# A change to a kernel

A Trainium2 kernel in raw Bass. Each change is traced through the code before it is run; then its result is given, and at the end why.

## The inputs

From the reference program:

~~~python
D_MODEL = 2048
BATCH = 1
SEQ = 256
DEPTH = 1
HEAD_DIM = 128
ATTN_WIDTH = D_MODEL // 2
N_ATTN_HEADS = ATTN_WIDTH // HEAD_DIM
CONV_WIDTH = D_MODEL - ATTN_WIDTH
CONV_GROUPS = CONV_WIDTH // HEAD_DIM
CONV_KERNEL = 31
ROT_DIM = HEAD_DIM // 4
ROPE_THETA = 500000.0
MOBA_BLOCK = 256
MOBA_TOPK = 3
Q_CHUNK = 32
D_FF = 4 * D_MODEL
FFN_CONV_KERNEL = 3
IN_COLS = 3 * ATTN_WIDTH + 2 * CONV_WIDTH
EPS = 1e-5
kernel_name = "hymba_moba_conformer_convffn"
_drawn_inputs = setup_inputs
def setup_inputs(seed: int = 0) -> dict:
    key = jax.random.key(seed)
    ks = jax.random.split(key, 16)
    f32 = jnp.float32
    nrm = lambda k, shape, s: jax.random.normal(k, shape, f32) * s
    return {
        "x": nrm(ks[0], (BATCH, SEQ, D_MODEL), 1.0),
        "norm_mix_g": 1.0 + nrm(ks[1], (DEPTH, D_MODEL), 0.02),
        "w_in": nrm(ks[2], (DEPTH, D_MODEL, IN_COLS), D_MODEL ** -0.5),
        "attn_out_g": 1.0 + nrm(ks[3], (DEPTH, ATTN_WIDTH), 0.02),
        "conv_dw_w": nrm(ks[4], (DEPTH, CONV_KERNEL, CONV_WIDTH), CONV_KERNEL ** -0.5),
        "conv_dw_b": nrm(ks[5], (DEPTH, CONV_WIDTH), 0.02),
        "conv_ln_g": 1.0 + nrm(ks[6], (DEPTH, CONV_WIDTH), 0.02),
        "conv_ln_b": nrm(ks[7], (DEPTH, CONV_WIDTH), 0.02),
        "w_out": nrm(ks[8], (DEPTH, D_MODEL, D_MODEL), D_MODEL ** -0.5),
        "norm_ffn_g": 1.0 + nrm(ks[9], (DEPTH, D_MODEL), 0.02),
        "w_up": nrm(ks[10], (DEPTH, D_MODEL, 2 * D_FF), D_MODEL ** -0.5),
        "ffn_dw_w": nrm(ks[11], (DEPTH, FFN_CONV_KERNEL, 2 * D_FF), FFN_CONV_KERNEL ** -0.5),
        "ffn_dw_b": nrm(ks[12], (DEPTH, 2 * D_FF), 0.02),
        "w_down": nrm(ks[13], (DEPTH, D_FF, D_MODEL), D_FF ** -0.5),
        "norm_final_g": 1.0 + nrm(ks[14], (D_MODEL,), 0.02),
    }
def setup_inputs(seed=0):
    import zlib
    import numpy as np
    out = dict(_drawn_inputs(seed))
    spreads = {}
    factors = {'attn_out_g': 5.025,
     'conv_dw_b': 3.365,
     'conv_ln_g': 6.344,
     'conv_ln_b': 7.953,
     'norm_ffn_g': 4.559,
     'ffn_dw_b': 4.75,
     'norm_final_g': 2.778}
    for name, (base, spread) in spreads.items():
        noise = np.random.default_rng([zlib.crc32(name.encode()), seed]).standard_normal(out[name].shape)
        drawn = base * np.exp(spread * noise) if base else spread * noise
        out[name] = __import__('jax').numpy.asarray(drawn.astype(out[name].dtype))
    for name, factor in factors.items():
        out[name] = (out[name] * factor).astype(out[name].dtype)
    return out
~~~

## The kernel

This version passes the check below. Parts that the changes do not touch are left out, as marked.

~~~python
import concourse.bass as bass
from concourse import mybir
P = 128
D_MODEL = 2048
SEQ = 256
HEAD = 128
HEADS = 8
ROT = 32
D_FF = 8192
CONV_K = 31
EPS = 1e-5
NEG = -3.0e38
KC = D_MODEL // P
TT = SEQ // P
# ... lines 15 to 19 left out
CONV_TILES = 8
C_EARLY = 7
# ... lines 22 to 26 left out
S_FFN = S_OUT + 8
GROUPS = 8
GC = D_FF // P // GROUPS
# ... lines 30 to 32 left out
U_FFN = 2 * S_FFN
# ... lines 34 to 45 left out
def build(nc, x_t, params, rope, final_g, slabs, out):
# ... lines 47 to 56 left out
    MX = HX + KC * 512 * 4
    XT = MX + KC * 512 * 4
    X2 = XT + KC * SEQ * 4
    VV = X2 + TT * D_MODEL * 4
# ... lines 61 to 63 left out
    IDT = CS + 2 * SEQ * 4
    ONE = IDT + P * 4
    ROTM = ONE + P * 4
    COP = ROTM + ROT * 4
    SML = COP + 4 * SEQ * 4
# ... lines 69 to 74 left out
    xn = at("xn", MX, [P, KC, SEQ])
    x_gain = at("x_gain", X2, [P, KC, SEQ])
    MXB = MX + HEADS * 512 * 4
    odd_taps = at("odd_taps", MXB, [P, SEQ])
    nrm = at("nrm", MXB + 1024, [P, 4, SEQ])
    conv = at("conv", MXB + 8192, [P, CONV_TILES, SEQ])
# ... lines 81 to 88 left out
    x2 = at("x2", X2, [P, TT, D_MODEL])
    v_tok = at("v_tok", VV, [P, TT, 1024])
    swish = at("swish", VV, [P, CONV_TILES, SEQ])
    sq = at("sq", VV, [P, 4, SEQ])
    sq_sum = at("sq_sum", VV + 4096, [P, 4, SEQ])
# ... lines 94 to 97 left out
    ident = at("ident", IDT, [P, P])
    ones = at("ones", ONE, [P, P])
    rotm = at("rotm", ROTM, [ROT, ROT])
    right_half = at("right_half", COP, [P, 4, SEQ])
    small = at("small", SML, [P, 64])
# ... lines 103 to 108 left out
    act32 = at("act32", MXB + 4 * PADW * 4 + 5120, [P, 2, SEQ])
    g_row = at("g_row", XT, [P, D_MODEL])
    negmax, L, ms, t1, t2, f = (small[:, 2 * i:2 * i + 2] for i in range(6))
    mhalf = small[:, 16:18]
# ... lines 113 to 126 stand in the diff
    S = {n: nc.alloc_semaphore(n) for n in names}
    slab_loaded = [nc.alloc_semaphore(f"slab_loaded{i}") for i in range(RAWS)]
    x_loaded = [nc.alloc_semaphore(f"x_loaded{i}") for i in range(4)]
# ... lines 130 to 141 left out
    CONSTS = 8
    WARM = 14
    with nc.Block() as block:
        @block.sync
        def _(sp):
            nq = KC // 4
            sp.dma_start(par[:, :C_CW], params[:, :C_CW]).then_inc(S["gain_loaded"], 16)
            for q in range(4):
# ... lines 150 to 152 left out
                sp.dma_start(raw[:, q // 2, half], slabs[q // 2, :, half]).then_inc(half_loaded[q], 16)
            for s in range(2, RAWS):
                sp.dma_start(raw[:, s, :], slabs[s, :, :]).then_inc(slab_loaded[s], 16)
                if s == 2:
                    sp.dma_start(par[:, C_CW:], params[:, C_CW:]).then_inc(S["consts_loaded"], 16)
                    sp.dma_start(cs[:, :, :], rope).then_inc(S["consts_loaded"], 16)
            with sp.Fori(1, SLABS // RAWS) as i:
                for s in range(RAWS):
# ... lines 161 to 167 stand in the diff
                sp.wait_ge(S["final_dve" if half else "final_act"], tk + 1)
                sp.dma_start(out[tk * P:(tk + 1) * P, half * 1024:(half + 1) * 1024],
                             x2[:, tk, half * 1024:(half + 1) * 1024]).then_inc(out_stored[k], 16)
            for k in range(4):
                sp.wait_ge(out_stored[k], 16)
        @block.gpsimd
        def _(pool):
            c = [0]
            def link(ins):
                c[0] += 1
                ins.then_inc(S["consts_ready"], 1)
                pool.wait_ge(S["consts_ready"], c[0])
            nc.gpsimd.memset(ones[:, :], 1.0).then_inc(S["consts_ready"], 1)
            c[0] += 1
            link(nc.gpsimd.memset(ident[:, :], 0.0))
            link(nc.gpsimd.affine_select(out=ident[:, :], in_=ident[:, :], compare_op=ALU.not_equal, fill=1.0,
                                         base=0, pattern=[[-1, P]], channel_multiplier=1))
            link(nc.gpsimd.memset(rotm[:, :], 0.0))
            link(nc.gpsimd.affine_select(out=rotm[:, :], in_=rotm[:, :], compare_op=ALU.not_equal, fill=-1.0,
                                         base=-ROT // 2, pattern=[[-1, ROT]], channel_multiplier=1))
            link(nc.gpsimd.affine_select(out=rotm[:, :], in_=rotm[:, :], compare_op=ALU.not_equal, fill=1.0,
                                         base=ROT // 2, pattern=[[-1, ROT]], channel_multiplier=1))
# ... lines 190 to 198 stand in the diff
                nc.gpsimd.affine_select(out=mask[:, b * P:(b + 1) * P], in_=mask[:, b * P:(b + 1) * P],
                                        compare_op=ALU.is_ge, fill=NEG, base=0,
                                        pattern=[[-1, P]], channel_multiplier=1).then_inc(S["mask_ready"], 1)
            for h in range(HEADS):
                pool.wait_ge(S["pv_sq"], h + 1)
                nc.gpsimd.tensor_tensor(t2, L, L, ALU.mult).then_inc(S["pool_chain"], 1)
                pool.wait_ge(S["pool_chain"], 3 * h + 1)
                nc.gpsimd.tensor_scalar(t2, t2, EPS, None, ALU.mult).then_inc(S["pool_chain"], 1)
                pool.wait_ge(S["pool_chain"], 3 * h + 2)
# ... lines 208 to 213 stand in the diff
                    .then_inc(S["fin_pow"], 1)
        @block.scalar
        def _(a):
            nq = KC // 4
            def split_hi(u, slab_count=None, before=None):
                n = split_index(u)
                if slab_count is None:
                    slab_count, before = slab_due(u // 2), n - HIS + 1
                a.wait_ge(slab_loaded[(u // 2) % RAWS], slab_count)
                if n >= HIS:
                    a.wait_ge(S["hi_used"], before)
                    a.wait_ge(S["lo_ready"], before)
                nc.scalar.activation(hi_unit(u), raw_unit(u), ACT.Copy).then_inc(S["hi_ready"], 1)
            def copy_half(t, done, banks=U, of="unit_done"):
                a.wait_ge(S[of], done)
                nc.scalar.activation(right_half[:, t % 4, :], banks[t % 4][:, SEQ:], ACT.Copy)\
                    .then_inc(S["half_copied"], 1)
            def squares(q, n):
                if n >= 1:
                    a.wait_ge(S["sq_added"], n)
                nc.scalar.activation(sq[:, :, :], x_res[:, q * nq:(q + 1) * nq, :], ACT.Square)\
                    .then_inc(S["squared"], 1)
            def split_x(n):
                for q in range(4):
# ... lines 238 to 246 stand in the diff
                last.then_inc(S["xg_ready"], 1)
            a.wait_ge(S["gain_loaded"], 16)
            for q in range(4):
# ... lines 250 to 256 stand in the diff
            def copy_v(half, scales):
                a.wait_ge(S["unit_done"], 2 * (S_V + 2) if half else 2 * S_GLU)
# ... lines 259 to 266 stand in the diff
            def softmax_exp(h):
                a.wait_ge(S["max_ready"], h + 1)
                nc.scalar.activation(probs[:, 0:P], scores[:, 0:P], ACT.Exp, bias=negmax[:, 0:1],
# ... lines 270 to 272 left out
            def copy_pt(h):
                a.wait_ge(S["pt_done"], h + 1)
                nc.scalar.activation(probs_t[:, :], DB[1][:, 0:384], ACT.Copy).then_inc(S["pt_copied"], 1)
            def square_pv(h):
                a.wait_ge(S["pv_done"], h + 1)
                for i in range(TT):
                    last = nc.scalar.activation(probs[:, i * P:(i + 1) * P], DB[2][:, i * P:(i + 1) * P], ACT.Square,
                                                scale=float(HEAD) ** -0.5, accum_out=ms[:, i:i + 1])
                last.then_inc(S["pv_sq"], 1)
            def attn_scale(h):
                a.wait_ge(S["factor_ready"], h + 1)
                for i in range(TT):
                    nc.scalar.activation(attn[:, i * P:(i + 1) * P], DB[2][:, i * P:(i + 1) * P], ACT.Copy,
                                         scale=f[:, i:i + 1]).then_inc(S["an_ready"], 1)
            def attn_hi(h):
                a.wait_ge(S["at_done"], h + 1)
                nc.scalar.activation(mixed[:, h, 0:SEQ], DB[3][:, 0:SEQ], ACT.Copy, scale=col(C_ATT + h))\
                    .then_inc(S["ahi_ready"], 1)
# ... lines 291 to 318 left out
            def swish_half(i):
                a.wait_ge(S["y_ready"], i + 1)
                for c in range(4 * i, 4 * i + 4):
                    nc.scalar.activation(swish[:, c, :], conv[:, c, :], ACT.Silu, scale=col(C_LG + c),
                                         bias=col(C_LB + c)).then_inc(S["swish_ready"], 1)
                a.wait_ge(S["swish_ready"], 4 * (i + 1))
                if i == 0:
                    a.wait_ge(S["y_ready"], 2)
                nc.scalar.activation(mixed[:, HEADS + 4 * i:HEADS + 4 * i + 4, 0:SEQ],
                                     swish[:, 4 * i:4 * i + 4, :], ACT.Copy).then_inc(S["chi_ready"], 1)
            for n in range(7):
# ... lines 330 to 340 stand in the diff
                        nc.scalar.activation(swish[:, 4 * i:4 * i + 4, :], conv[:, 4 * i:4 * i + 4, :],
                                             ACT.Square).then_inc(S["csq_done"], 1)
# ... lines 343 to 350 stand in the diff
                    copy_half(TILES_IN + 4 * n + k, u + 2, U if n % 2 == 0 else DB)
                if n >= 4:
                    a.wait_ge(S["res_ready"], 4 * (n + 1))
                    squares(n - 4, n)
                    if n < 6:
                        times_gain(xn, n - 4, C_FFN)
            for k in range(4):
                a.wait_ge(S["res_ready"], 4 * 6 + k + 1)
                copy_half(TILES_IN + 4 * 7 + k, k + 1, DB, "last_tiles")
                c = 2 * nq + k
                ins = nc.scalar.activation(xn[:, c, :], x_res[:, c, :], ACT.Copy, scale=col(C_FFN + c))
            ins.then_inc(S["xg_ready"], 1)
            a.wait_ge(S["sq_added"], 7)
            for k in range(4):
# ... lines 365 to 379 stand in the diff
                    ahead = k + AHEAD
                    if not (last and ahead >= G_UNITS):
                        split_hi(U_FFN + ahead,
                                 g * (16 * G_SLABS // RAWS) + slab_due(S_FFN + ahead // 2),
                                 g * G_UNITS + (H_FFN + ahead - HIS + 1))
                    if last and k > 2 * GC and k % 2 == 0:
                        for tk in range(TT):
                            block_squares((k - 2 * GC) // 2 - 1, tk)
                    if k < 2 * GC:
                        copy_half(k, g * G_UNITS + (U_FFN + k + 1))
# ... lines 390 to 396 left out
            def block_squares(n, tk):
# ... lines 398 to 400 left out
                nc.scalar.activation(junk[:, :], x2[:, tk, n * 512:(n + 1) * 512], ACT.Square,
                                     scale=float(D_MODEL) ** -0.5,
# ... lines 403 to 406 left out
            for tk in range(TT):
                block_squares(3, tk)
                a.wait_ge(S["fin_pow"], tk + 1)
                nc.scalar.activation(x2[:, tk, 0:1024], x2[:, tk, 0:1024], ACT.Copy,
                                     scale=rs2[:, tk:tk + 1]).then_inc(S["final_act"], 1)
        @block.vector
        def _(v):
            chain = [0]
            def link(ins):
                chain[0] += 1
                ins.then_inc(S["dve_chain"], 1)
                v.wait_ge(S["dve_chain"], chain[0])
            def split_lo(u, ready=None):
                v.wait_ge(S["hi_ready"], split_index(u) + 1 if ready is None else ready)
                nc.vector.tensor_tensor(lo_unit(u), raw_unit(u), hi_unit(u).bitcast(f32), ALU.subtract)\
                    .then_inc(S["lo_ready"], 1)
            def add_halves(out_ap, t, copied=None):
                v.wait_ge(S["half_copied"], t + 1 if copied is None else copied)
                return nc.vector.tensor_tensor(out_ap, U[t % 4][:, 0:SEQ], right_half[:, t % 4, :], ALU.add)
            def add_squares(n, q):
# ... lines 427 to 447 stand in the diff
                    nc.vector.tensor_tensor(hx[:, 4 * q:4 * q + 4, SEQ:], xn[:, 4 * q:4 * q + 4, :],
                                            hx[:, 4 * q:4 * q + 4, 0:SEQ].bitcast(f32), ALU.subtract)\
# ... lines 450 to 461 stand in the diff
            nc.vector.memset(glu[:, :, 0:CONV_K - 1], 0.0).then_inc(S["pad_ready"], 1)
            v.wait_ge(S["consts_loaded"], 32)
            taps = [0]
            OPS = CONV_K + 1
            def conv_ops(n, tiles=CONV_TILES):
                until = max(taps[0], min(taps[0] + n, tiles * OPS))
                for k in range(taps[0], until):
                    i, j = divmod(k, OPS)
                    if k >= 2:
                        v.wait_ge(S["conv_op"], k - 1)
                    if j == CONV_K:
                        v.wait_ge(S["conv_op"], k)
                        ins = nc.vector.tensor_tensor(conv[:, i, :], conv[:, i, :], odd_taps[:, :], ALU.add)
                    else:
                        acc = odd_taps[:, :] if j % 2 else conv[:, i, :]
                        win, w = glu[:, i, j:j + SEQ], col(C_CW + CONV_K * i + j)
                        if j == 0:
                            v.wait_ge(S["glu_ready"], i + 1)
                            v.wait_ge(S["pad_ready"], 1)
                            ins = nc.vector.tensor_scalar(acc, win, w, col(C_CB + i), ALU.mult, ALU.add)
                        elif j == 1:
                            ins = nc.vector.tensor_scalar(acc, win, w, None, ALU.mult)
                        else:
                            ins = nc.vector.scalar_tensor_tensor(acc, win, w, acc, ALU.mult, ALU.add)
# ... lines 486 to 491 stand in the diff
                add_halves(glu[:, j, CONV_K - 1:], t).then_inc(S["tile_freed"], 1)
            def glu_gate_in(j, t):
                ins = add_halves(conv[:, j, :], t)
                ins.then_inc(S["tile_freed"], 1)
                v.wait_ge(S["tile_freed"], t + 1)
                v.sem_inc(S["glu_in"], 1)
            def glu_gate(j):
                v.wait_ge(S["sig_ready"], j + 1)
                nc.vector.tensor_tensor(glu[:, j, CONV_K - 1:], glu[:, j, CONV_K - 1:], sig[:, :], ALU.mult)\
                    .then_inc(S["glu_ready"], 1)
            def rope_rows(h):
                rows, by_cos, by_sin = qk[0:ROT, h % 2, :, :], nrm[0:ROT, 0:2, :], nrm[0:ROT, 2:4, :]
                v.wait_ge(S["tile_freed"], first_tile(S_QK + h) + 2)
# ... lines 505 to 508 left out
                nc.vector.tensor_tensor(rows, by_cos, by_sin, ALU.add).then_inc(S["roped"], 1)
            def row_max(h):
                v.wait_ge(S["scores_done"], h + 1)
                v.wait_ge(S["mask_ready"], 3)
# ... lines 513 to 516 left out
                nc.vector.tensor_scalar(negmax, t1, -1.0, None, ALU.mult).then_inc(S["max_ready"], 1)
            def attn_lo(h):
                v.wait_ge(S["ahi_ready"], h + 1)
                nc.vector.scalar_tensor_tensor(mixed[:, h, SEQ:], DB[3][:, 0:SEQ], col(C_ATT + h),
                                               mixed[:, h, 0:SEQ].bitcast(f32), ALU.mult, ALU.subtract)\
                    .then_inc(S["alo_ready"], 1)
# ... lines 523 to 540 left out
            for h in range(HEADS + 1):
# ... lines 542 to 545 left out
                if h < HEADS:
                    add_halves(qk[:, h % 2, 0, :], t).then_inc(S["tile_freed"], 1)
                else:
                    glu_value(CONV_TILES - 1, t)
                if h >= 1:
                    row_max(h - 1)
                split_lo(u + AHEAD)
                conv_ops(CONV_QK, C_EARLY)
                if h >= 2:
# ... lines 555 to 563 stand in the diff
                    half = conv[:, 4 * i:4 * i + 4, :]
                    nc.vector.tensor_tensor(half, half, row.to_broadcast([P, 4, SEQ]), op).then_inc(S[done], 1)
            def swish_lo(i):
                c = slice(HEADS + 4 * i, HEADS + 4 * i + 4)
                v.wait_ge(S["chi_ready"], i + 1)
                nc.vector.tensor_tensor(mixed[:, c, SEQ:], swish[:, 4 * i:4 * i + 4, :],
                                        mixed[:, c, 0:SEQ].bitcast(f32), ALU.subtract)\
                    .then_inc(S["clo_ready"], 1)
# ... lines 572 to 599 stand in the diff
                    for k in ks:
                        v.wait_ge(S["half_copied"], TILES_IN + 4 * n + k + 1)
                        nc.vector.tensor_tensor(right_half[:, k, :], right_half[:, k, :],
                                                x_res[:, 4 * (n % 4) + k, :], ALU.add).then_inc(S["half_added"], 1)
                    for k in ks:
# ... lines 605 to 615 stand in the diff
            v.wait_ge(S["pad_ready"], 2)
            G_LINKS = GC * 5
            chain_ffn = chain[0]
            def group(g, last):
# ... lines 620 to 627 left out
                for k in range(G_UNITS):
                    if k < 2 * GC:
                        side, fc = k % 2, k // 2
                        u4, c = up[:, k % 4, :], cv[:, k % 4, :]
                        add_halves(u4[:, 2:2 + SEQ], k, g * (2 * GC) + (T_FFN + k + 1))\
                            .then_inc(S["tile_freed"], 1)
                        v.wait_ge(S["tile_freed"], g * (2 * GC) + (T_FREED + k + 1))
# ... lines 635 to 637 left out
                        ins = nc.vector.scalar_tensor_tensor(c, u4[:, 0:SEQ], w(0), c, ALU.mult, ALU.add)
                        ins.then_inc(S["cv_ready"], 1)
                        if side == 1:
# ... lines 641 to 643 left out
                            v.sem_inc(S["act_ready"], 1)
# ... lines 645 to 655 left out
                    if k % 2 == 1:
# ... lines 657 to 659 left out
                        v.wait_ge(S["unit_done"], g * G_UNITS + (U_FFN + k + 1))
                        for tk in range(TT):
                            blk = x2[:, tk, n * 512:(n + 1) * 512]
                            if n == 0:
                                v.wait_ge(S["x2_copied"], 8)
# ... lines 665 to 689 left out
            for tk in range(TT):
                v.wait_ge(S["last_block"], tk + 1)
                blk = x2[:, tk, 1536:]
                nc.vector.tensor_tensor(blk, DB[(6 + tk) % 4][:, :], blk, ALU.add).then_inc(S["down_freed"], 1)
# ... lines 694 to 702 left out
        def _(pe):
            def mm(dst, lhsT, rhs, start, stop):
                return nc.tensor.matmul(dst, lhsT, rhs, start=start, stop=stop)
# ... lines 706 to 736 left out
            def token_unit(u, banks, src, chunks, first, final, ready, need=None):
# ... lines 738 to 741 left out
                for n, (i, tk) in enumerate(order):
                    c = chunks[i]
                    if need is not None and (tk == 0):
                        need(c)
                    xh, xl = src[:, c, tk * P:(tk + 1) * P], src[:, c, SEQ + tk * P:SEQ + (tk + 1) * P]
                    mm(banks[tk][:, :], xh, hi[:, i, :], first and i == 0, False)
                    last = mm(banks[tk][:, :], xl, hi[:, i, :], False, False)
                last.then_inc(S["hi_used"], 1)
                pe.wait_ge(S["lo_ready"], ready)
                for tk in range(TT):
                    for i, c in enumerate(chunks):
# ... lines 753 to 774 stand in the diff
                mm(DB[3][:, 0:P], ones[:, :], ones[:, :], True, True)
# ... lines 776 to 790 stand in the diff
                if h == 0:
                    pe.wait_ge(S["v_ready"], 4)
                if h >= 2:
                    pe.wait_ge(S["alo_ready"], h - 1)
                mm(DB[3][0:ROT, :], rotm[:, :], qk[0:ROT, h % 2, :, :].rearrange("p a t -> p (a t)"), True, True)\
                    .then_inc(S["rope_done"], 1)
            def scores_mm(h):
# ... lines 798 to 800 left out
                mm(DB[0][:, P:384], q[:, P:SEQ], k[:, :], True, True).then_inc(S["scores_done"], 1)
# ... lines 802 to 807 left out
            def pv_mm(h):
# ... lines 809 to 812 left out
                mm(DB[2][:, P:SEQ], probs_t[:, 2 * P:], v_tok[:, 1, cols], False, True).then_inc(S["pv_done"], 1)
            def attn_transpose(h):
                pe.wait_ge(S["an_ready"], 2 * (h + 1))
                for i in range(TT):
                    last = nc.tensor.transpose(DB[3][:, i * P:(i + 1) * P], attn[:, i * P:(i + 1) * P],
                                               ident[:, :])
                last.then_inc(S["at_done"], 1)
# ... lines 820 to 823 left out
            def pair(s, h):
                for i in range(2):
                    u, t = 2 * s + i, first_tile(s) + i
                    if t >= 4:
                        pe.wait_ge(S["tile_freed"], t - 3)
                    between = None
                    if h is not None and h >= 0:
                        between = (lambda: rope_mm(h)) if i == 0 else (lambda: middle(h))
# ... lines 832 to 846 left out
            for n in range(8):
                for i in range(2):
# ... lines 849 to 851 left out
                    c0 = (n // 4) * 8 + 4 * i
                    if n < 4:
                        pe.wait_ge(S["alo_ready"], 4 * (i + 1))
                    else:
                        pe.wait_ge(S["clo_ready"], i + 1)
                    banks = U if n % 2 == 0 else DB
                    if n == 7 and i == 1:
                        pe.wait_ge(S["lo_ready"], split_index(u) + 1)
                        for k in range(4):
                            for c in range(4):
                                mm(banks[k][:, :], hi[:, c, k, :], mixed[:, c0 + c, :], False, False)
                            for c in range(4):
                                last = mm(banks[k][:, 0:SEQ], lo[:, c, k, :], mixed[:, c0 + c, 0:SEQ], False, c == 3)
                            last.then_inc(S["last_tiles"], 1)
                        pe.wait_ge(S["last_tiles"], 4)
                        pe.sem_inc(S["hi_used"], 1)
                        pe.sem_inc(S["unit_done"], 1)
# ... lines 869 to 875 stand in the diff
                            if n == 0:
                                pe.wait_ge(S["tile_freed"], TILES_IN - 3 + k)
                            elif n == 1:
                                pe.wait_ge(S["alo_ready"], HEADS)
                            else:
                                pe.wait_ge(S["res_ready"], 4 * (n - 2) + k + 1)
# ... lines 882 to 920 stand in the diff
                for tk in range(TT):
                    tok = slice(tk * P, (tk + 1) * P)
                    for i in range(2):
                        hi = hi_unit(u + i).rearrange("p (k e) -> p k e", e=512)
                        lo = lo_unit(u + i).rearrange("p (k e) -> p k e", e=512)
                        for k in range(4):
                            c = 4 * i + k
                            xh, xl = act[:, c, tok], act[:, c, SEQ + tk * P:SEQ + (tk + 1) * P]
                            dst = DB[(6 + tk) % 4][:, :]
                            mm(dst, xh, hi[:, k, :], c == 0, False)
                            mm(dst, xh, lo[:, k, :], False, False)
                            last = mm(dst, xl, hi[:, k, :], False, c == 7)
                    last.then_inc(S["last_block"], 1)
            def group(g, last=False):
# ... lines 935 to 940 stand in the diff
                    if isinstance(g, int) and g == 0:
                        if n == 0:
                            pe.wait_ge(S["x2_copied"], 8)
# ... lines 944 to 947 left out
                    if last and n == 3:
                        last_down(U_FFN + g * G_UNITS + 2 * GC + 6)
                        break
                    for i in range(2):
                        k = 2 * GC + 2 * n + i
                        need = None
                        if n == 0:
                            need = lambda c: pe.wait_ge(S["act_lo"], g * GC + (c + 1))
# ... lines 956 to 1009 left out
~~~

## The check

Each version is built for the chip and then run in the instruction-level simulator with its race detector on. The run must end, and the outputs must be finite and agree with the reference within bounds. A version can fail by a data race, a semaphore race, a deadlock, NaN or inf, wrong values, a read of memory that it has not written, or a refusal by the build. The simulator fills memory that was never written with NaN and refuses most reads of bytes that still belong to an earlier tile.

## Change 1, to the kernel above

~~~diff
--- before.py
+++ after.py
@@ -113,14 +113,16 @@
     eps = small[:, 18:19]
     ssq = small[:, 20:28]
     rs1, rs2 = small[:, 28:30], small[:, 30:32]
-    v_ms, v_rs = small[:, 32:34], small[:, 34:36]
+    tok_ms, tok_rs = small[:, 32:34], small[:, 34:36]
+    diag = nrm[:, 0, :].rearrange("p (a t) -> p a t", a=TT)
+    mean_part, mean_row, factor_row = nrm[:, 1, :], nrm[:, 2, :], nrm[:, 3:4, :]
     bank = [nc.alloc_psum_tensor(f"bank{i}", [P, 512], f32) for i in range(8)]
     U, DB = bank[:4], bank[4:]
     names = ("gain_loaded consts_loaded g_loaded consts_ready hi_ready hi_used lo_ready unit_done "
-             "half_copied half_added tile_freed squared sq_added sq_summed tok_summed v_ms_ready v_rs_ready mask_ready xg_ready var_ready root_ready xn_ready "
+             "half_copied half_added tile_freed squared sq_added tok_summed tok_ms_ready tok_rs_ready diag_ready row_ready row_out mask_ready xg_ready xn_ready "
              "xhi_ready xlo_ready dve_chain glu_in sig_ready glu_ready conv_op v_ready "
              "qk_ready roped rope_done scores_done max_ready exp_done pt_done pt_copied pv_done pv_sq pool_chain factor_ready "
-             "an_ready at_done ahi_ready alo_ready mean_done mean_out centered csq_done cvar_done y_ready "
+             "an_ready at_done ahi_ready alo_ready part_done part_out mean_done mean_out centered csq_done y_ready "
              "swish_ready chi_ready clo_ready res_ready x2t_done x2_copied "
              "cv_ready gate_ready act_ready act_hi act_lo down_freed "
              "fin_in fin_sq fin_pow pad_ready last_tiles last_block final_dve final_act").split()
@@ -161,7 +163,7 @@
                     src = slabs[bass.ds(i * RAWS + s, 1), :, :].rearrange("a p n -> p (a n)")
                     sp.wait_ge(S["unit_done"], i * (2 * RAWS) + (2 * s + 2 - 2 * RAWS))
                     sp.dma_start(raw[:, s, :], src).then_inc(slab_loaded[s], 16)
-            sp.wait_ge(S["x2t_done"], 2)
+            sp.wait_ge(S["x2t_done"], 3)
             sp.dma_start(g_row[:, :], final_g).then_inc(S["g_loaded"], 16)
             for k in range(4):
                 tk, half = k // 2, k % 2
@@ -190,9 +192,12 @@
             link(nc.gpsimd.memset(mhalf, -0.5))
             link(nc.gpsimd.memset(eps, EPS))
             assert c[0] == CONSTS
-            pool.wait_ge(S["v_ms_ready"], 1)
-            nc.gpsimd.tensor_tensor(v_rs, v_ms, mhalf, ALU.pow).then_inc(S["v_rs_ready"], 1)
+            def norm_factor(n):
+                pool.wait_ge(S["tok_ms_ready"], n + 1)
+                nc.gpsimd.tensor_tensor(tok_rs, tok_ms, mhalf, ALU.pow).then_inc(S["tok_rs_ready"], 1)
+            norm_factor(0)
             pool.wait_ge(S["unit_done"], 2 * S_GLU)
+            pool.wait_ge(S["xn_ready"], 4)
             nc.gpsimd.memset(mask[:, :], 0.0).then_inc(S["mask_ready"], 1)
             for n, b in enumerate((0, 2)):
                 pool.wait_ge(S["mask_ready"], n + 1)
@@ -208,6 +213,8 @@
                 nc.gpsimd.tensor_tensor(t2, t2, ms, ALU.add).then_inc(S["pool_chain"], 1)
                 pool.wait_ge(S["pool_chain"], 3 * h + 3)
                 nc.gpsimd.tensor_tensor(f, t2, mhalf, ALU.pow).then_inc(S["factor_ready"], 1)
+            norm_factor(1)
+            norm_factor(2)
             for tk in range(TT):
                 pool.wait_ge(S["fin_sq"], tk + 1)
                 nc.gpsimd.tensor_tensor(rs2[:, tk:tk + 1], rs1[:, tk:tk + 1], mhalf[:, 0:1], ALU.pow)\
@@ -238,9 +245,6 @@
                     a.wait_ge(S["xn_ready"], 4 * n + q + 1)
                     nc.scalar.activation(hx[:, q * nq:(q + 1) * nq, 0:SEQ], xn[:, q * nq:(q + 1) * nq, :], ACT.Copy)\
                         .then_inc(S["xhi_ready"], 1)
-            def root(n):
-                a.wait_ge(S["var_ready"], n + 1)
-                nc.scalar.activation(nrm[:, 1, :], nrm[:, 0, :], ACT.Sqrt).then_inc(S["root_ready"], 1)
             def times_gain(dst, q, gain):
                 for c in range(q * nq, (q + 1) * nq):
                     last = nc.scalar.activation(dst[:, c, :], x_res[:, c, :], ACT.Copy, scale=col(gain + c))
@@ -250,7 +254,6 @@
                 a.wait_ge(x_loaded[q], 16)
                 times_gain(x_gain, q, C_MIX)
                 squares(q, q)
-            root(0)
             split_x(0)
             for u in range(2 * S_GLU, 2 * S_GLU + AHEAD):
                 split_hi(u)
@@ -259,8 +262,8 @@
                 for tk in range(TT):
                     nc.scalar.activation(v_tok[:, tk, half * 512:(half + 1) * 512], DB[half * 2 + tk][:, :], ACT.Copy,
                                          scale=scales[tk]).then_inc(S["v_ready"], 1)
-            a.wait_ge(S["v_rs_ready"], 1)
-            copy_v(0, [v_rs[:, tk:tk + 1] for tk in range(TT)])
+            a.wait_ge(S["tok_rs_ready"], 1)
+            copy_v(0, [tok_rs[:, tk:tk + 1] for tk in range(TT)])
             def sigmoid(j):
                 a.wait_ge(S["glu_in"], j + 1)
                 nc.scalar.activation(sig[:, :], conv[:, j, :], ACT.Sigmoid).then_inc(S["sig_ready"], 1)
@@ -330,11 +333,15 @@
                 u = 2 * (S_OUT + n)
                 if n == 3:
                     swish_half(0)
+                if n == 0:
+                    sigmoid(CONV_TILES - 1)
+                    attn_scale(HEADS - 1)
                 split_hi(u + AHEAD)
                 if n == 0:
-                    attn_scale(HEADS - 1)
                     attn_hi(HEADS - 1)
-                    sigmoid(CONV_TILES - 1)
+                    a.wait_ge(S["part_done"], 1)
+                    nc.scalar.activation(mean_part, DB[0][:, 0:SEQ], ACT.Copy, scale=1.0 / (CONV_TILES * P))\
+                        .then_inc(S["part_out"], 1)
                 if n == 2:
                     for i in range(2):
                         a.wait_ge(S["centered"], i + 1)
@@ -343,8 +350,6 @@
                 if n == 3:
                     swish_half(1)
                 split_hi(u + 1 + AHEAD)
-                if n == 2:
-                    root(1)
                 for k in range(4):
                     if n >= 1:
                         a.wait_ge(S["res_ready"], 4 * (n - 1) + k + 1)
@@ -365,15 +370,17 @@
                 a.wait_ge(S["res_ready"], 4 * 7 + k + 1)
                 nc.scalar.activation(sq[:, k, :], x_res[:, 3 * nq + k, :], ACT.Square).then_inc(S["squared"], 1)
             times_gain(xn, 3, C_FFN)
-            root(2)
-            for tk in (1, 0):
-                a.wait_ge(S["x2t_done"], 2 - tk)
-                for i in range(4):
-                    nc.scalar.activation(x2[:, tk, i * 512:(i + 1) * 512], (DB if tk == 0 else U)[i][:, :],
-                                         ACT.Copy).then_inc(S["x2_copied"], 1)
-                if tk == 1:
-                    split_x(1)
-                    split_hi(U_FFN + 1)
+            def copy_x2(tk, i, done):
+                a.wait_ge(S["x2t_done"], done)
+                nc.scalar.activation(x2[:, tk, i * 512:(i + 1) * 512], (DB if tk == 0 else U)[i][:, :],
+                                     ACT.Copy).then_inc(S["x2_copied"], 1)
+            for i in range(3):
+                copy_x2(1, i, 1)
+            split_x(1)
+            split_hi(U_FFN + 1)
+            for i in range(4):
+                copy_x2(0, i, 2)
+            copy_x2(1, 3, 3)
             split_hi(U_FFN + 2)
             def group(g, last):
                 for k in range(G_UNITS):
@@ -427,21 +434,20 @@
                 v.wait_ge(S["squared"], n + 1)
                 nc.vector.tensor_reduce(sq_sum[:, q, :], sq[:, :, :].rearrange("p c t -> p t c"), axis=AX.X,
                                         op=ALU.add).then_inc(S["sq_added"], 1)
-            def inverse_root(n, total, width):
-                link(nc.vector.tensor_scalar(nrm[:, 0, :], total, 1.0 / width, EPS, ALU.mult, ALU.add))
-                v.sem_inc(S["var_ready"], 1)
-                v.wait_ge(S["root_ready"], n + 1)
-                link(nc.vector.reciprocal(nrm[:, 2, :], nrm[:, 1, :]))
-                link(nc.vector.scalar_tensor_tensor(nrm[:, 1, :], nrm[:, 2, :], -0.5, nrm[:, 2, :],
-                                                    ALU.mult, ALU.mult))
-                link(nc.vector.tensor_tensor(nrm[:, 1, :], nrm[:, 1, :], nrm[:, 0, :], ALU.mult))
-                link(nc.vector.scalar_tensor_tensor(nrm[:, 3, :], nrm[:, 1, :], 1.5, nrm[:, 2, :],
-                                                    ALU.add, ALU.mult))
-            def norm_x(n, src):
+            def norm_row(n, sums, width):
+                v.wait_ge(S["tok_summed"], n + 1)
+                nc.vector.tensor_scalar(tok_ms, sums, 1.0 / width, EPS, ALU.mult, ALU.add)\
+                    .then_inc(S["tok_ms_ready"], 1)
+                v.wait_ge(S["tok_rs_ready"], n + 1)
+                for tk in range(TT):
+                    nc.vector.tensor_scalar(diag[:, tk, :], ident[:, :], tok_rs[:, tk:tk + 1], None, ALU.mult)\
+                        .then_inc(S["diag_ready"], 1)
+                v.wait_ge(S["row_ready"], n + 1)
+            def norm_x(n, src, row):
                 for q in range(4):
                     v.wait_ge(S["xg_ready"], 4 * n + q + 1)
                     nc.vector.tensor_tensor(xn[:, 4 * q:4 * q + 4, :], src[:, 4 * q:4 * q + 4, :],
-                                            nrm[:, 3:4, :].to_broadcast([P, 4, SEQ]), ALU.mult)\
+                                            row.to_broadcast([P, 4, SEQ]), ALU.mult)\
                         .then_inc(S["xn_ready"], 1)
                 for q in range(4):
                     v.wait_ge(S["xhi_ready"], 4 * n + q + 1)
@@ -450,12 +456,9 @@
                         .then_inc(S["xlo_ready"], 1)
             for q in range(4):
                 add_squares(q, q)
-            v.wait_ge(S["sq_summed"], 1)
-            inverse_root(0, DB[2][:, 0:SEQ], D_MODEL)
-            norm_x(0, x_gain)
-            v.wait_ge(S["tok_summed"], 1)
-            nc.vector.tensor_scalar(v_ms, DB[3][:, 0:TT], 1.0 / D_MODEL, EPS, ALU.mult, ALU.add)\
-                .then_inc(S["v_ms_ready"], 1)
+            v.wait_ge(S["consts_ready"], CONSTS)
+            norm_row(0, DB[3][:, 0:TT], D_MODEL)
+            norm_x(0, x_gain, DB[2][:, SEQ:].rearrange("p (a t) -> p a t", a=1))
             for u in range(2 * S_GLU, 2 * S_GLU + AHEAD):
                 split_lo(u)
             v.wait_ge(S["unit_done"], 2 * S_GLU)
@@ -486,6 +489,7 @@
                     ins.then_inc(S["conv_op"], 1)
                 taps[0] = until
             CONV_GLU = (6, 7)
+            CONV_LAST = (8, 12)
             CONV_QK = 9
             CONV_V = (30, 28)
             def glu_value(j, t):
@@ -555,9 +559,10 @@
                     attn_lo(h - 2)
                 if h < HEADS:
                     add_halves(qk[:, h % 2, 1, :], t + 1).then_inc(S["tile_freed"], 1)
+                else:
+                    glu_gate_in(CONV_TILES - 1, t + 1)
                 split_lo(u + 1 + AHEAD)
                 if h == HEADS:
-                    glu_gate_in(CONV_TILES - 1, t + 1)
                     conv_ops(CONV_TILES * OPS, C_EARLY)
             def by_rows(op, row, done):
                 for i in range(2):
@@ -572,28 +577,30 @@
             for n in range(8):
                 u = 2 * (S_OUT + n)
                 banks = U if n % 2 == 0 else DB
+                if n == 0:
+                    glu_gate(CONV_TILES - 1)
+                    conv_ops(CONV_LAST[0])
+                    attn_lo(HEADS - 1)
                 if n < 7:
                     split_lo(u + AHEAD)
                 if n == 0:
-                    attn_lo(HEADS - 1)
-                    glu_gate(CONV_TILES - 1)
-                    conv_ops(12)
+                    conv_ops(CONV_LAST[1])
                 if n == 2:
                     v.wait_ge(S["mean_done"], 1)
-                    link(nc.vector.tensor_scalar(nrm[:, 2, :], DB[0][:, 0:SEQ], 1.0 / (CONV_TILES * P), None,
-                                                 ALU.mult))
+                    v.wait_ge(S["part_out"], 1)
+                    link(nc.vector.scalar_tensor_tensor(mean_row, DB[0][:, 0:SEQ], 1.0 / (CONV_TILES * P), mean_part,
+                                                        ALU.mult, ALU.add))
                     v.sem_inc(S["mean_out"], 1)
                     by_rows(ALU.subtract, nrm[:, 2:3, :], "centered")
                 if n == 3:
                     swish_lo(0)
                 if n < 7:
                     split_lo(u + 1 + AHEAD)
-                if n == 0:
-                    conv_ops(CONV_TILES * OPS)
                 if n == 2:
-                    v.wait_ge(S["cvar_done"], 1)
-                    inverse_root(1, DB[1][:, 0:SEQ], CONV_TILES * P)
-                    by_rows(ALU.mult, nrm[:, 3:4, :], "y_ready")
+                    norm_row(1, DB[1][:, 0:TT], CONV_TILES * P)
+                    link(nc.vector.tensor_scalar(nrm[:, 3, :], DB[1][:, SEQ:], 1.0, None, ALU.mult))
+                    v.sem_inc(S["row_out"], 1)
+                    by_rows(ALU.mult, factor_row, "y_ready")
                 if n == 3:
                     swish_lo(1)
                 for ks in ((range(4),) if n < 7 else ((0,), (1,), (2,), (3,))):
@@ -605,11 +612,12 @@
                         v.wait_ge(S["half_added"], 4 * n + k + 1)
                         nc.vector.tensor_tensor(x_res[:, 4 * (n % 4) + k, :], banks[k][:, 0:SEQ],
                                                 right_half[:, k, :], ALU.add).then_inc(S["res_ready"], 1)
+                if n == 0:
+                    conv_ops(CONV_TILES * OPS)
                 if 4 <= n < 7:
                     add_squares(n, n - 4)
-            v.wait_ge(S["sq_summed"], 2)
-            inverse_root(2, U[3][:, 0:SEQ], D_MODEL)
-            norm_x(1, xn)
+            norm_row(2, U[3][:, 0:TT], D_MODEL)
+            norm_x(1, xn, U[3][:, SEQ:].rearrange("p (a t) -> p a t", a=1))
             split_lo(U_FFN + 1)
             split_lo(U_FFN + 2)
             nc.vector.memset(up[:, :, 0:2], 0.0).then_inc(S["pad_ready"], 1)
@@ -753,22 +761,26 @@
                         xh = src[:, c, tk * P:(tk + 1) * P]
                         last = mm(banks[tk][:, :], xh, lo[:, i, :], False, final and i == len(chunks) - 1)
                 last.then_inc(S["unit_done"], 1)
-            def sum_squares(n):
-                parts = [sq_sum[:, q, :] for q in range(4 if n == 0 else 3)]
-                parts += [sq[:, k, :] for k in range(4 if n == 1 else 0)]
+            def token_sums(bank, parts, need):
                 for q, part in enumerate(parts):
-                    if q < 3 or n == 0:
-                        pe.wait_ge(S["sq_added"], 4 * n + q + 1)
-                    else:
-                        pe.wait_ge(S["squared"], 7 + q - 2)
-                    last = mm((DB[2] if n == 0 else U[3])[:, 0:SEQ], ones[:, :], part, q == 0, q == len(parts) - 1)
-                last.then_inc(S["sq_summed"], 1)
-            def v_unit(u, banks, src, c0, first, final):
+                    need(q)
+                    for tk in range(TT):
+                        last = nc.tensor.matmul(bank[:, tk:tk + 1], part[:, tk * P:(tk + 1) * P], ones[:, 0:1],
+                                                start=q == 0 and tk == 0, stop=q == len(parts) - 1 and tk == TT - 1,
+                                                skip_group_check=True)
+                last.then_inc(S["tok_summed"], 1)
+            def spread_row(n, bank):
+                pe.wait_ge(S["diag_ready"], TT * (n + 1))
+                mm(bank[:, SEQ:], ones[:, :], diag.rearrange("p a t -> p (a t)"), True, True)\
+                    .then_inc(S["row_ready"], 1)
+            def v_unit(u, banks, src, c0, first, final, between=None):
                 w = raw_unit(u).rearrange("p (k e) -> p k e", e=512)
                 for tk in range(TT):
                     for k in range(4):
                         last = mm(banks[tk][:, :], src[:, c0 + k, tk * P:(tk + 1) * P], w[:, k, :],
                                   first and k == 0, final and k == 3)
+                    if tk == 0 and between is not None:
+                        between()
                 last.then_inc(S["unit_done"], 1)
             pe.wait_ge(S["consts_ready"], 1)
             for _ in range(WARM):
@@ -776,15 +788,12 @@
             for i in range(4):
                 if i == 2:
                     pe.wait_ge(S["consts_ready"], CONSTS)
-                    sum_squares(0)
-                    for tk in range(TT):
-                        for q in range(4):
-                            last = mm(DB[3][:, tk:tk + 1], sq_sum[:, q, tk * P:(tk + 1) * P], ones[:, 0:1],
-                                      q == 0, q == 3)
-                    last.then_inc(S["tok_summed"], 1)
+                    token_sums(DB[3], [sq_sum[:, q, :] for q in range(4)],
+                               lambda q: pe.wait_ge(S["sq_added"], q + 1))
                 pe.wait_ge(half_loaded[i], 16)
                 pe.wait_ge(S["xg_ready"], i + 1)
-                v_unit(i, DB[0:2], x_gain, 4 * i, i == 0, i == 3)
+                v_unit(i, DB[0:2], x_gain, 4 * i, i == 0, i == 3,
+                       between=(lambda: spread_row(0, DB[2])) if i == 2 else None)
             pe.wait_ge(S["xlo_ready"], 4)
             def rope_mm(h):
                 pe.wait_ge(S["tile_freed"], first_tile(S_QK + h) + 2)
@@ -869,7 +878,9 @@
                         continue
                     if n == 3 and i == 0:
                         pe.wait_ge(S["mean_out"], 1)
-                        pe.wait_ge(S["var_ready"], 2)
+                        pe.wait_ge(S["row_out"], 1)
+                    if n == 1 and i == 0:
+                        pe.wait_ge(S["part_out"], 1)
                     pe.wait_ge(S["hi_ready"], split_index(u) + 1)
                     for k in range(4):
                         if i == 0:
@@ -882,39 +893,47 @@
                         for c in range(4):
                             last = mm(banks[k][:, :], hi[:, c, k, :], mixed[:, c0 + c, :], i == 0 and c == 0, False)
                     last.then_inc(S["hi_used"], 1)
+                    if n == 0 and i == 0:
+                        attn_transpose(HEADS - 1)
+                    if n == 0 and i == 1:
+                        pe.wait_ge(S["conv_op"], C_EARLY * (CONV_K + 1))
+                        for c in range(C_EARLY):
+                            last = mm(DB[0][:, 0:SEQ], ones[:, :], conv[:, c, :], c == 0, c == C_EARLY - 1)
+                        last.then_inc(S["part_done"], 1)
                     if n == 2 and i == 0:
                         pe.wait_ge(S["conv_op"], CONV_TILES * (CONV_K + 1))
                         pe.wait_ge(S["res_ready"], 5)
-                        for c in range(CONV_TILES):
-                            last = mm(DB[0][:, 0:SEQ], ones[:, :], conv[:, c, :], c == 0, c == CONV_TILES - 1)
-                        last.then_inc(S["mean_done"], 1)
+                        mm(DB[0][:, 0:SEQ], ones[:, :], conv[:, CONV_TILES - 1, :], True, True)\
+                            .then_inc(S["mean_done"], 1)
                     if n == 2 and i == 1:
                         pe.wait_ge(S["res_ready"], 6)
-                        for c in range(CONV_TILES):
-                            pe.wait_ge(S["csq_done"], c // 4 + 1)
-                            last = mm(DB[1][:, 0:SEQ], ones[:, :], swish[:, c, :], c == 0, c == CONV_TILES - 1)
-                        last.then_inc(S["cvar_done"], 1)
+                        token_sums(DB[1], [swish[:, c, :] for c in range(CONV_TILES)],
+                                   lambda c: pe.wait_ge(S["csq_done"], c // 4 + 1))
                     pe.wait_ge(S["lo_ready"], split_index(u) + 1)
                     for k in range(4):
                         for c in range(4):
                             last = mm(banks[k][:, 0:SEQ], lo[:, c, k, :], mixed[:, c0 + c, 0:SEQ], False,
                                       i == 1 and c == 3)
                     last.then_inc(S["unit_done"], 1)
-                    if n == 0 and i == 0:
-                        attn_transpose(HEADS - 1)
+                    if n == 2 and i == 1:
+                        spread_row(1, DB[1])
             def to_tokens(tk, chunks):
                 for d in chunks:
                     last = nc.tensor.transpose((DB if tk == 0 else U)[d // 4][:, (d % 4) * P:(d % 4 + 1) * P],
                                                x_res[:, d, tk * P:(tk + 1) * P], ident[:, :])
                 return last
             pe.wait_ge(S["res_ready"], 28)
-            to_tokens(1, range(12))
-            sum_squares(1)
+            to_tokens(1, range(12)).then_inc(S["x2t_done"], 1)
+            def need_squares(q):
+                if q < 3:
+                    pe.wait_ge(S["sq_added"], 4 + q + 1)
+                else:
+                    pe.wait_ge(S["squared"], 7 + q - 2)
+            token_sums(U[3], [sq_sum[:, q, :] for q in range(3)] + [sq[:, k, :] for k in range(4)], need_squares)
             pe.wait_ge(S["res_ready"], 32)
-            pe.wait_ge(S["var_ready"], 3)
-            to_tokens(1, range(12, KC)).then_inc(S["x2t_done"], 1)
             to_tokens(0, range(KC)).then_inc(S["x2t_done"], 1)
-            pe.wait_ge(S["x2_copied"], 4)
+            spread_row(2, U[3])
+            pe.wait_ge(S["x2_copied"], 3)
             def last_down(u):
                 for i in range(2):
                     pe.wait_ge(S["lo_ready"], split_index(u + i) + 1)
@@ -935,6 +954,12 @@
                 for k in range(2 * GC):
                     if not (isinstance(g, int) and g == 0 and k < 4):
                         pe.wait_ge(S["tile_freed"], g * (2 * GC) + (TILES_IN + k - 3))
+                    if isinstance(g, int) and g == 0:
+                        if k == 1:
+                            pe.wait_ge(S["xn_ready"], 8)
+                            to_tokens(1, range(12, KC)).then_inc(S["x2t_done"], 1)
+                        if k == 3:
+                            pe.wait_ge(S["x2_copied"], 8)
                     tile_unit(U_FFN + k, k % 4, hx, g * G_UNITS + (H_FFN + k + 1),
                               first_x=4 if isinstance(g, int) and g == 0 and k == 0 else None)
                 for n in range(4):
~~~

### Trace

1. Inventory, in diff order.
 - Names: `tok_ms`/`tok_rs` in `small[:, 32:36]`; `diag`, `mean_part`, `mean_row`, `factor_row` are rows 0 to 3 of `nrm`; six semaphores go, seven come.
 - SP: `g_row` load waits `x2t_done` 3.
 - Pool: `norm_factor` 0, 1, 2; `xn_ready` 4 before the mask.
 - ACT: `root` removed; sigmoid and `attn_scale` moved; `mean_part` copied from DB[0]; x2 copies split 3+4+1.
 - DVE: `inverse_root` becomes `norm_row`; `norm_x` reads a PSUM row; `glu_gate_in` and the conv tail moved; `factor_row` copied.
 - PE: `token_sums`, `spread_row`, early partial mean, transposes 12..15 delayed into group 0.

2. Arithmetic. In `token_sums`, `part[:, tk*P:(tk+1)*P]` is stationary and `ones[:, 0:1]` moving, so output partition m holds the sum of token tk*128+m. `tok_ms` is the mean plus EPS, and Pool raises it to -0.5. `diag[:, tk, :]` is ident times that scalar; `ones.T @ diag` gives each token's factor on all 128 partitions, 256 columns. The formula matches the removed reciprocal root.

3. Do the flags in `token_sums` lose a column? Only q=0, tk=0 has start. The Trainium skill's page PSUM says this clears the bits of the whole bank on the written quadrants. Column 1's first matmul has start False and finds a clear bit, so it overwrites; later parts add. Starting both columns would also have been harmless at q=0. `stop` comes only at the last tk, and `skip_group_check=True` stands on every such matmul. Later `spread_row` starts afresh in columns SEQ: and the sums are not accumulated again.

4. First norm, for a cycle. PE at i=2 waits `sq_added` 4, sums into DB[3], incs `tok_summed` to 1. DVE has waited `consts_ready` 8, so `ident` is written. Then `tok_ms_ready` 1, Pool, `tok_rs_ready` 1, two diag writes, `diag_ready` 2. PE is in `v_unit(2)` between tk 0 and 1, needing `xg_ready` 3, which ACT reaches without the row. `row_ready` 1 releases DVE. No cycle.

5. Is DB[2] overwritten while `norm_x(0)` reads it? Units 2 and 3 write DB[0:2]; after them stands `pe.wait_ge(S["xlo_ready"], 4)`, later than all four xn multiplies on DVE. DB[3]'s two columns are read before `tok_ms_ready`. Each multiply has one PSUM input, which is legal for VectorE.

6. Waits lost with `v_ms_ready`. It used to come after `norm_x(0)`, so it held the mask memset behind the reads of `x_gain`. The new `pool.wait_ge(S["xn_ready"], 4)` replaces that. The mask's address is left out; PE's reads are covered by `unit_done`. ACT's `copy_v(0)` overwrites `sq_sum` only after unit 2*S_GLU, issued by PE after the sums.

7. Reuse of `tok_rs`. `norm_factor(1)` needs `tok_ms_ready` 2, DVE after `tok_summed` 2, PE after `csq_done`, ACT well after the v copies. PE has also waited `v_ready` 4. Ordered.

8. Moved DVE work at h=8. `glu_gate_in(7)` before `split_lo(u+1+AHEAD)` is the order that h<8 already uses for `add_halves`. It writes conv[7], and conv ops are capped at 7 tiles. Could sigmoid 7 overwrite `sig` before gate 6 has read it? Conv tile 6 begins at op 192 with `glu_ready` 7; GLU, V and QK quotas sum to about 86+58+81=225, so that wait appears to be passed before `glu_in` 8; some calls are left out.

9. Output n=0. ACT: sigmoid(7), `attn_scale(7)`, split_hi, `attn_hi(7)`, wait `part_done`. DVE: gate 7, ops 224..231, `attn_lo(7)`, split_lo. PE: unit 0 hi matmuls, `attn_transpose(7)`, lo; unit 1 needs `alo_ready` 8, then `conv_op` 224, then part. Can ACT's first split_hi block the transpose? It needs `hi_used` and `lo_ready` for an older unit; PE incs `hi_used` for unit 0 before the transpose, and DVE's lo for that unit is earlier work. Hence `ahi_ready` 8, `alo_ready` 8, `part_done` 1 follow, and neither split of unit u+1+AHEAD is needed first.

10. DB[0] for the partial mean. Its earlier readers are head 7's softmax, finished before `alo_ready` 8. ACT's read is closed by `part_out` 1 at n=1, i=0. conv[0..6] are complete at 224, while DVE writes only conv[7] and `odd_taps`. `mean_part` sits at MXB+2048, beyond `odd_taps` (MXB to MXB+1024); RoPE's use of that row ended before head 7's scores.

11. n=2. Final ops reach 256 after n=0's residuals, before `res_ready` 5. PE writes conv[7]'s sum; DVE forms DB[0]/1024 + `mean_part`, one PSUM input. The eight tiles are counted once each. Next PE use of DB[0] waits `mean_out`.

12. Variance. `res_ready` 6 frees DB[1]. `token_sums` waits `csq_done` 1 for c 0..3, 2 for 4..7. PE finishes unit 1's lo and then waits `diag_ready` 4; DVE's `split_lo(u+1+AHEAD)` before it needs ACT's split, whose `hi_used` was posted before `token_sums`. `row_ready` 2, copy to row 3, `row_out`. n=3 waits `row_out`. `swish_half(0)` overwrites `nrm` with mixed, but only after `y_ready` 2, when diag and factor are consumed.

13. Last norm. PE: U[0..2] transposed, `x2t_done` 1; sums in U[3] after `sq_added` 5,6,7 and `squared` 8..11 (total 4+3+4=11). DB transposes, `x2t_done` 2. `spread_row(2)` waits `diag_ready` 6. Diag overwrites mixed[8]'s lo half; `tok_summed` 3 follows all PE reads of mixed.

14. Does the delayed transpose deadlock? ACT: three copies, `split_x(1)`, split_hi, four DB copies, then `x2t_done` 3. PE: `x2_copied` 3, tile 0 in U[0], whose hi was split in the n=6 trip (AHEAD is left out; the only splits after it and before `group` are U_FFN+1 and +2). Tile 0 needs hx from `split_x(1)`, which precedes the blocked copy. At k=1, `xn_ready` 8 proves DVE read the U[3] row; the transpose releases ACT. k=3 waits `x2_copied` 8 before U[3]; DB down blocks wait it too.

15. SP's `g_row` overwrites XT only after the third transpose, which follows `xn_ready` 8 and so ACT's `times_gain`, and all residual reads. Correct final count.

16. Weighing. No cycle or unordered access was found. The riskiest new access is the U[3] reuse, row then transpose, closed by `pe.wait_ge(S["xn_ready"], 8)` and by `x2_copied` 8 at k=3. Remaining doubt is in unseen aliases and the group check. The forecast is a pass.

Verdict before the run: it passes the check (chance of passing: 83 in 100).

### Result

The version passed the check.

## Why change 1 passed

A near version failed with a data race:

~~~text
RaceCondition: Single-core race (core 0)
WRITE(mask_65) without proper synchronization with prior op READ(x_gain_55) which is DVE instruction #11, but this WRITE is only synchronized with DVE instructions through #7.
Prior Instruction I-1331 : DVE TensorTensor wait:S[xg_ready]>=4 out=[dt.float32@xn_54_set+3072:[[4096, 128], [1, 1024]]] in=[dt.float32@x_gain_55_set+3072:[[4096, 128], [1, 1024]], dt.float32@bank6_set+256:[[512, 128], [0, 4], [1, 256]]] op=AluOpType.mult  update:S[xn_ready]++1
Current Instruction I-190 :  PL Memset wait:S[unit_done]>=4 out=[dt.float32@mask_65_set:[[384, 128], [1, 384]]] mode=Const constant=0  update:S[mask_ready]++1
~~~

From that version to this one:

~~~diff
--- before.py
+++ after.py
@@ -198,4 +198,5 @@
             norm_factor(0)
             pool.wait_ge(S["unit_done"], 2 * S_GLU)
+            pool.wait_ge(S["xn_ready"], 4)
             nc.gpsimd.memset(mask[:, :], 0.0).then_inc(S["mask_ready"], 1)
             for n, b in enumerate((0, 2)):
~~~

The tightest spot is the mask memset on Pool. Before the change Pool waited `v_ms_ready`, which DVE raised only after `norm_x(0, x_gain)`, so that wait also ordered the memset behind every DVE read of `x_gain`. Now `tok_ms_ready` rises before `norm_x`, and `norm_factor(0)` gives no such order. `unit_done` at `2 * S_GLU` does not either: PE's first units wait for `xg_ready` and, through `spread_row`, `diag_ready`, not for `xn_ready`. The line that keeps it right is `pool.wait_ge(S["xn_ready"], 4)`, since all four multiplies increment `xn_ready`.

The near version lacks only that line. Its message names the pair: the memset of `mask_65`, waiting `unit_done` >= 4, against DVE #11, a multiply that reads `x_gain_55`. Counting DVE's printed work, four reductions, one `tensor_scalar` and two `diag` writes make seven; the four multiplies are #8 to #11. "Only through #7" is thus the second `diag` write, seen through `diag_ready` 2, and #11 is the last multiply.

The rule comes from the message and code: a write needs a wait that covers the last read of the same bytes by each other engine. That `mask` overlaps `x_gain` comes from the message; the address of `mask` is left out.

The trace in hindsight. The forecast was right. Step 6 decided it: it saw that the removed `v_ms_ready` wait had "held the mask memset behind the reads of `x_gain`" and named the new `xn_ready` 4 wait as its replacement. The near run confirms this, and settles the doubt over the address of `mask`: it does alias `x_gain`. Step 16 called the U[3] reuse the riskiest access; no run shows that order broken. One sentence of step 3 is false: starting both columns at q=0 would not have been harmless. The second start would clear the bank's bits again, column 0's included, so the q=1 matmul into column 0 would overwrite the q=0 part instead of adding to it. The code starts only at q=0, tk=0, so the forecast does not rest on that sentence. Step 8's total of 225, step 12's `split_lo` order and step 14's last split rest partly on left-out calls or on AHEAD. The pass shows no fault there or in the group check of step 3 under the simulator; behaviour on a chip was not run.

To carry over. When a semaphore wait is replaced by one raised earlier on the producer's queue, list every buffer reuse that the old wait ordered by its position, and find for each a wait covering the last reader, here `xn_ready` 4 before the memset of `mask`.
